# A change to a kernel

A Trainium2 kernel in raw Bass. Each change is traced through the code before it is run; then its result is given, and at the end why.

## The inputs

From the reference program:

~~~python
D_MODEL = 1024
BATCH = 1
SEQ = 1024
DEPTH = 1
DEC_BATCH = 1
DEC_SEQ = 32
PAST_LEN = 2048
CHUNK = 64
Q_BLOCK = 128
EPS = 1e-6
SB_HEADS = 8
SB_DIM = 64
SB_W = SB_HEADS * SB_DIM
MLA_HEADS = 8
MLA_NOPE = 64
MLA_ROPE = 32
MLA_V = 64
Q_RANK = 384
KV_RANK = 256
ROPE_THETA = 10000.0
MLA_W = MLA_HEADS * MLA_V
MIX_W = SB_W + MLA_W
SPLITS = (SB_W, 2 * SB_W, 3 * SB_W, 3 * SB_W + Q_RANK, 3 * SB_W + Q_RANK + KV_RANK)
IN_COLS = 3 * SB_W + Q_RANK + KV_RANK + MLA_ROPE
N_GROUPS = 4
EXP_PER_GROUP = 8
N_EXPERTS = N_GROUPS * EXP_PER_GROUP
TOP_K = 2
D_EXPERT = 256
kernel_name = 'streaming_hybrid_sb_mla_hmoe'
_drawn_inputs = setup_inputs
def setup_inputs(seed: int = 0) -> dict:
    key = jax.random.key(seed)
    ks = iter(jax.random.split(key, 48))
    f32 = jnp.float32
    def nrm(shape, scale=1.0):
        return jax.random.normal(next(ks), shape, f32) * scale
    def gain(n):
        return 1.0 + nrm((DEPTH, n), 0.05)
    D = D_MODEL
    return {
        'x_prompt': nrm((BATCH, SEQ, D)),
        'x_sample': nrm((DEC_BATCH, DEC_SEQ, D)),
        'cache_sb_k': nrm((DEPTH, DEC_BATCH, PAST_LEN, SB_HEADS, SB_DIM)),
        'cache_sb_v': nrm((DEPTH, DEC_BATCH, PAST_LEN, SB_HEADS, SB_DIM)),
        'cache_mla_ckv': nrm((DEPTH, DEC_BATCH, PAST_LEN, KV_RANK)),
        'cache_mla_kpe': nrm((DEPTH, DEC_BATCH, PAST_LEN, MLA_ROPE)),
        'c_prompt': nrm((BATCH, D)),
        'c_sample': nrm((DEC_BATCH, D)),
        'w_ada': nrm((DEPTH, D, 6 * D), 0.5 * D ** -0.5),
        'b_ada': nrm((DEPTH, 6 * D), 0.02),
        'g_mix': gain(D),
        'w_in': nrm((DEPTH, D, IN_COLS), D ** -0.5),
        'g_sb_q': gain(SB_DIM),
        'g_sb_k': gain(SB_DIM),
        'g_qa': gain(Q_RANK),
        'w_qb': nrm((DEPTH, Q_RANK, MLA_HEADS * (MLA_NOPE + MLA_ROPE)), Q_RANK ** -0.5),
        'g_kva': gain(KV_RANK),
        'w_kvb': nrm((DEPTH, KV_RANK, MLA_HEADS * (MLA_NOPE + MLA_V)), KV_RANK ** -0.5),
        'g_mq_nope': gain(MLA_NOPE),
        'g_mk_nope': gain(MLA_NOPE),
        'g_mq_pe': gain(MLA_ROPE),
        'g_mk_pe': gain(MLA_ROPE),
        'w_out': nrm((DEPTH, MIX_W, D), MIX_W ** -0.5),
        'g_ffn': gain(D),
        'w_rg': nrm((DEPTH, D, N_GROUPS), D ** -0.5),
        'b_rg': nrm((DEPTH, N_GROUPS), 0.01),
        'w_re': nrm((DEPTH, D, N_EXPERTS), D ** -0.5),
        'b_re': nrm((DEPTH, N_EXPERTS), 0.01),
        'w_gate': nrm((DEPTH, N_EXPERTS, D, D_EXPERT), D ** -0.5),
        'w_up': nrm((DEPTH, N_EXPERTS, D, D_EXPERT), D ** -0.5),
        'w_down': nrm((DEPTH, N_EXPERTS, D_EXPERT, D), D_EXPERT ** -0.5),
    }
def setup_inputs(seed=0):
    import zlib
    import numpy as np
    out = dict(_drawn_inputs(seed))
    spreads = {}
    factors = {'cache_sb_k': 5.928,
     'cache_mla_ckv': 5.691,
     'cache_mla_kpe': 8.0,
     'g_sb_q': 8.0,
     'g_qa': 8.0,
     'w_qb': 2.675,
     'g_mq_nope': 8.0,
     'g_mk_nope': 8.0,
     'g_mq_pe': 8.0,
     'g_ffn': 3.109,
     'b_rg': 8.0,
     'b_re': 8.0}
    for name, (base, spread) in spreads.items():
        noise = np.random.default_rng([zlib.crc32(name.encode()), seed]).standard_normal(out[name].shape)
        drawn = base * np.exp(spread * noise) if base else spread * noise
        out[name] = __import__('jax').numpy.asarray(drawn.astype(out[name].dtype))
    for name, factor in factors.items():
        out[name] = (out[name] * factor).astype(out[name].dtype)
    return out
~~~

## The kernel

This version passes the check below. Parts that the changes do not touch are left out, as marked.

~~~python
from contextlib import ExitStack
import numpy as np
import concourse.bass as bass
from concourse import mybir
F32 = mybir.dt.float32
BF16 = mybir.dt.bfloat16
U32 = mybir.dt.uint32
I32 = mybir.dt.int32
ALU = mybir.AluOpType
ACT = mybir.ActivationFunctionType
AX = mybir.AxisListType
P = 128
D = 1024
KD = D // P
SEQ, DEC, PAST = 1024, 32, 2048
PT = SEQ // P
NT = PT + 1
TOK = SEQ + DEC
SBH, SBD = 8, 64
MH, NOPE, ROPE, MV = 8, 64, 32, 64
MK = NOPE + ROPE
QR, KR = 384, 256
SBW = SBH * SBD
INC = 3 * SBW + QR + KR + ROPE
EPS = 1e-6
NEG = -1e30
NG, EPG, NE, DE = 4, 8, 32, 256
SB_SCALE = SBD ** -0.5
MLA_SCALE = MK ** -0.5
PTILES = PAST // P
SKEYS = PAST + DEC
# ... lines 32 to 34 left out
ROWS = {}
# ... lines 36 to 62 left out
    def sb(self, name, shape, dt=F32):
        t = self.stack.enter_context(self.nc.sbuf_tensor(name, shape, dt))
        return t
    def ps(self, name, shape, dt=F32):
# ... lines 67 to 79 left out
def phase_a(nc, io, g):
    with ExitStack() as stack:
# ... lines 82 to 85 left out
        CT = 512 // P
# ... lines 87 to 186 left out
        def _(dve):
# ... lines 188 to 211 left out
            for j in range(BLOCKS):
                at = j * CT
# ... lines 214 to 222 left out
def phase_b(nc, io, g):
    with ExitStack() as stack:
        m = Memory(nc, stack)
        x, x_in, st, U = g.x, g.x_in, g.st, g.U
        xstat, xrms, xrec, xn_done, ht_mm = g.xstat, g.xrms, g.xrec, g.xn_done, g.ht_mm
        hT = m.sb("b_hT", [P, KD, P])
        sq = m.sb("b_sq", [P, D])
        qk = m.sb("b_qk", [P, 2 * SBH, SBD])
        qlat = m.sb("b_qlat", [P, QR])
        qlatT = m.sb("b_qlatT", [P, QR // P, P])
        ckvT = m.sb("b_ckvT", [P, KR // P, P])
        kpe = m.sb("b_kpe", [P, 2 * ROPE])
        qf = m.sb("b_qf", [P, MH, MK])
        kf = m.sb("b_kf", [P, MH, MK])
        qsT = m.sb("b_qsT", [P, 4, P])
        ksT = m.sb("b_ksT", [P, 4, P])
        qmT = m.sb("b_qmT", [MK, MH, P])
        rot = m.sb("b_rot", [P, MH, ROPE])
        sth = m.sb("b_sth", [P, 48])
        ckv = g.ckv_new
        U2 = m.ps("b_U2", [P, 512])
        UL = m.ps("b_UL", [P, 2, 512])
        TA, TB, X = (m.ps(n, [P, 512]) for n in ("b_TA", "b_TB", "b_X"))
# ... lines 246 to 254 left out
        row = {n: g.rows[:, a:b] for n, (a, b) in ROWS.items()}
        def last(i):
            return isinstance(i, int) and i == PT
        def width(i):
            return DEC if last(i) else P
        def tiles(engine, body, steps=None):
# ... lines 261 to 263 left out
                steps.straight()
            with engine.Fori(1, PT - 1) as i:
                if steps:
                    steps.enter(i - 1, per)
                body(i)
# ... lines 269 to 275 stand in the diff
                T = width(i)
                sp.wait_ge(e0, i + 1)
                sp.dma_start(g.qs_dram[:, :, bass.ds(i * P, T)].rearrange("a p t -> p a t"),
                             qsT[:, :, 0:T]).then_inc(st_qs, 16)
# ... lines 280 to 321 stand in the diff
            def transposes(dst, src, w, n, T, sem, wait):
                for s, v in wait:
                    pe.wait_ge(s, v)
                for j in range(n):
                    end = nc.tensor.transpose(dst[0:w, j * P:j * P + T], src(j), g.ident[0:T, 0:T])
                end.then_inc(sem, 1)
            def hT_of(i):
                T = width(i)
                pe.wait_ge(xn_done, i + 1)
                for k in range(KD):
                    end = nc.tensor.transpose(U[k // 4][:, (k % 4) * P:(k % 4) * P + T],
                                               x[0:T, k * P:(k + 1) * P], g.ident[0:T, 0:T])
                end.then_inc(ht_mm, 1)
            def project(dst, c0, c1, T, sem, follow=False):
                for k in range(KD):
                    if follow:
                        pe.wait_ge(ht_first, k + 1)
                    end = nc.tensor.matmul(dst[0:T, 0:c1 - c0], lhsT=hT[:, k, 0:T], rhs=g.w_in[:, k, c0:c1],
# ... lines 340 to 352 stand in the diff
                T = width(i)
                if part == 0:
                    pe.wait_ge(qk_norm, i + 1)
                    transposes(TA, lambda j: pairs(0)(j)[0:T], P, 4, T, r0, [(latTa_done, i + 1)])
                    transposes(TB, lambda j: pairs(SBH)(j)[0:T], P, 4, T, r1, [(kv_evac, i + 1)])
                    pe.wait_ge(mla_norm, i + 1)
                    transposes(X, lambda j: qf[0:T, j, :], MK, 4, T, r2, [(kv_evac, i + 1)])
                elif part == 1:
                    transposes(TA, lambda j: qf[0:T, 4 + j, :], MK, 4, T, r3, [(e0, i + 1)])
                    transposes(TB, lambda j: kf[0:T, j, :], MK, 4, T, r4, [(e1, i + 1)])
                    transposes(X, lambda j: kf[0:T, 4 + j, :], MK, 4, T, r5, [(e2, i + 1)])
            def body(i):
                T, first = width(i), isinstance(i, int) and i == 0
                if not first:
                    pe.wait_ge(ht_done, i)
# ... lines 368 to 391 stand in the diff
                    pe.wait_ge(e4, i)
                for j in range(QR // P):
                    nc.tensor.transpose(TA[:, j * P:j * P + T], qlat[0:T, j * P:(j + 1) * P], g.ident[0:T, 0:T])
                for j in range(KR // P):
                    end = nc.tensor.transpose(TB[:, j * P:j * P + T], ckv[0:T, j * P:(j + 1) * P],
                                               g.ident[0:T, 0:T])
# ... lines 398 to 410 stand in the diff
                if first:
                    pe.wait_ge(g.w_qb_loaded, 16)
                for c in range(2):
                    for k in range(QR // P):
# ... lines 415 to 418 left out
                if not first:
                    pe.wait_ge(e5, i)
                else:
                    pe.wait_ge(g.w_kvb_loaded, 16)
                for c, dst in enumerate((X, TB)):
                    for k in range(KR // P):
                        end = nc.tensor.matmul(dst[0:T, :], lhsT=ckvT[:, k, 0:T],
# ... lines 426 to 434 stand in the diff
                T = width(i)
                act.wait_ge(x_in, 16 * i + 16)
                nc.scalar.activation(sq[0:T, :], x[0:T, :], ACT.Square, scale=D ** -0.5,
# ... lines 438 to 464 stand in the diff
                nc.scalar.activation(sq[0:T, 0:QR], UL[0:T, 0, 0:QR], ACT.Square, scale=QR ** -0.5,
                                     accum_out=st[0:T, 2:3])
                nc.scalar.activation(sq[0:T, QR:QR + KR], UL[0:T, 1, 0:KR], ACT.Square, scale=KR ** -0.5,
                                     accum_out=st[0:T, 3:4])
                nc.scalar.activation(sq[0:T, QR + KR:QR + KR + ROPE], UL[0:T, 1, KR:KR + ROPE], ACT.Square,
                                     scale=ROPE ** -0.5, accum_out=st[0:T, 4:5]).then_inc(lat_sq, 1)
                act.wait_ge(lat_sq, i + 1)
                nc.scalar.activation(st[0:T, 5:8], st[0:T, 2:5], ACT.Sqrt, bias=g.eps[0:T]).then_inc(lat_rms, 1)
                if not first:
# ... lines 474 to 489 stand in the diff
                                     scale=SBD ** -0.5).then_inc(qk_sq, 1)
                act.wait_ge(latT_mm, i + 1)
                nc.scalar.activation(ckvT[:, :, 0:T], TB[:, 0:KR].rearrange("p (j t) -> p j t", t=P)[:, :, 0:T],
                                     ACT.Copy).then_inc(latTb_done, 1)
# ... lines 494 to 504 stand in the diff
                act.wait_ge(kv_mm, i + 1)
                for c, src in enumerate((X, TB)):
                    heads = src[0:T, :].rearrange("p (h n) -> p h n", n=NOPE + MV)
                    nc.scalar.activation(kf[0:T, 4 * c:4 * c + 4, 0:NOPE], heads[:, :, 0:NOPE], ACT.Copy)
                    end = nc.scalar.activation(
                        g.v_m[0:T, i, c * 256:(c + 1) * 256].rearrange("p (h n) -> p h n", n=MV),
                        heads[:, :, NOPE:], ACT.Copy)
                end.then_inc(kv_evac, 1)
# ... lines 513 to 520 stand in the diff
            rope_c = lambda i, T: g.rope[0:T, i, 0:ROPE]
            rope_s = lambda i, T: g.rope[0:T, i, ROPE:2 * ROPE]
            def xn_of(i):
                T = width(i)
                dve.wait_ge(xrms, i + 1)
                nc.vector.reciprocal(st[0:T, 0:1], st[0:T, 1:2]).then_inc(xrec, 1)
                dve.wait_ge(xrec, i + 1)
                nc.vector.tensor_scalar(x[0:T, :], x[0:T, :], st[0:T, 0:1], None, ALU.mult).then_inc(xn_done, 1)
            def hT_of(i):
# ... lines 530 to 536 stand in the diff
                        end.then_inc(ht_first, 1)
                if not (isinstance(i, int) and i == 0):
                    end.then_inc(ht_done, 1)
            def back(i, part):
                T = width(i)
                if part == 0:
                    dve.wait_ge(r0, i + 1)
                    if not (isinstance(i, int) and i == 0):
                        dve.wait_ge(st_qs, 16 * i)
                    nc.vector.tensor_copy(qsT[:, :, 0:T], TA[:, :].rearrange("p (j t) -> p j t", t=P)[:, :, 0:T]
                                          ).then_inc(e0, 1)
                else:
                    dve.wait_ge(r3, i + 1)
                    if not (isinstance(i, int) and i == 0):
                        dve.wait_ge(st_qm, 16 * i)
                    nc.vector.tensor_copy(qmT[:, 4:8, 0:T],
                                          TA[0:MK, :].rearrange("p (j t) -> p j t", t=P)[:, :, 0:T]
                                          ).then_inc(e3, 1)
            def spread(ap, heads, width, T):
                return ap.unsqueeze(2).broadcast_to([T, heads, width])
            def body(i):
                T, first = width(i), isinstance(i, int) and i == 0
# ... lines 559 to 563 left out
                nc.vector.scalar_tensor_tensor(qlat[0:T, :], UL[0:T, 0, 0:QR], st[0:T, 5:6], row["g_qa"][0:T],
                                               ALU.mult, ALU.mult)
                nc.vector.scalar_tensor_tensor(ckv[0:T, :], UL[0:T, 1, 0:KR], st[0:T, 6:7], row["g_kva"][0:T],
                                               ALU.mult, ALU.mult).then_inc(lat_norm, 1)
# ... lines 568 to 571 left out
                swapped = kpe[0:T, 0:ROPE].rearrange("p (a b) -> p a b", a=2)[:, ::-1, :]
# ... lines 573 to 580 left out
                dve.wait_ge(latT_mm, i + 1)
                nc.vector.tensor_copy(qlatT[:, :, 0:T], TA[:, 0:QR].rearrange("p (j t) -> p j t", t=P)[:, :, 0:T]
                                      ).then_inc(latTa_done, 1)
                dve.wait_ge(qk_sq, i + 1)
                nc.vector.tensor_reduce(sth[0:T, 0:16], sq[0:T, :].rearrange("p (h d) -> p h d", d=SBD), AX.X,
                                        ALU.add).then_inc(qk_red, 1)
                dve.wait_ge(qk_rms, i + 1)
                step(nc.vector.reciprocal(sth[0:T, 16:32], sth[0:T, 16:32]))
                step(nc.vector.tensor_tensor(qk[0:T], qk[0:T], spread(sth[0:T, 16:32], 16, SBD, T), ALU.mult))
                for a, name in ((0, "g_sb_q"), (SBH, "g_sb_k")):
                    end = nc.vector.tensor_tensor(
# ... lines 592 to 600 stand in the diff
                sqh = sq[0:T, 0:768].rearrange("p (h d) -> p h d", d=MK)
                nc.vector.tensor_reduce(sth[0:T, 0:8], sqh[:, :, 0:NOPE], AX.X, ALU.add)
                step(nc.vector.tensor_reduce(sth[0:T, 16:24], sqh[:, :, NOPE:], AX.X, ALU.add))
                dve.wait_ge(kv_evac, i + 1)
                kn = sq[0:T, 0:512].rearrange("p (h d) -> p h d", d=NOPE)
# ... lines 606 to 608 left out
                nc.vector.tensor_scalar(sth[0:T, 16:24], sth[0:T, 16:24], 1.0 / ROPE, None, ALU.mult
                                        ).then_inc(mla_red, 1)
                dve.wait_ge(mla_rms, i + 1)
# ... lines 612 to 618 left out
                gain = lambda name, w: row[name][0:T].unsqueeze(1).broadcast_to([T, MH, w])
                nc.vector.tensor_tensor(qf[0:T, :, 0:NOPE], qf[0:T, :, 0:NOPE], gain("g_mq_nope", NOPE), ALU.mult)
                nc.vector.tensor_tensor(kf[0:T, :, 0:NOPE], kf[0:T, :, 0:NOPE], gain("g_mk_nope", NOPE), ALU.mult)
                nc.vector.tensor_copy(kf[0:T, :, NOPE:],
                                      kpe[0:T, ROPE:2 * ROPE].unsqueeze(1).broadcast_to([T, MH, ROPE]))
                step(nc.vector.tensor_tensor(qf[0:T, :, NOPE:], qf[0:T, :, NOPE:], gain("g_mq_pe", ROPE), ALU.mult))
                half = ROPE // 2
                for a, b in ((0, half), (half, 0)):
                    end = nc.vector.tensor_tensor(
                        rot[0:T, :, a:a + half], qf[0:T, :, NOPE + b:NOPE + b + half],
                        rope_s(i, T)[:, a:a + half].unsqueeze(1).broadcast_to([T, MH, half]), ALU.mult)
                step(end)
                step(nc.vector.tensor_tensor(qf[0:T, :, NOPE:], qf[0:T, :, NOPE:],
# ... lines 632 to 641 stand in the diff
        ROWG = P // DEC
        z = m.sb("c_z", [P, 4, SKEYS])
        v_s = m.sb("c_v", [P, PTILES, SBW])
        ckv_s = g.key_region[:].rearrange("p (t n) -> p t n", n=KR)
        work = g.work
        kc, cc = g.kc, g.cc
        kT4 = work[:, 0:1024].rearrange("p (b j n) -> p b j n", b=2, j=4)
        kf = work[:, 1024:2560].rearrange("p (b h n) -> p b h n", b=2, h=MH)
        kTm = work[0:MK, 2560:3584].rearrange("p (h n) -> p h n", h=MH)
        sq = work[:, 3584:4096].rearrange("p (h n) -> p h n", h=MH)
# ... lines 652 to 667 left out
        S, M = (m.ps(n, [P, 512]) for n in ("c_S", "c_M"))
        wa_in = m.sems("c_wa_in0 c_wa_in1")
        sum_mm, sum_out, mod_mm, mod_done = m.sems("c_sum_mm c_sum_out c_mod_mm c_mod_done")
        A, B, C, DB, E, F = (m.ps(n, [P, 512]) for n in ("c_A", "c_B", "c_C", "c_D", "c_E", "c_F"))
# ... lines 672 to 679 left out
        gain = g.rows[:, slice(*ROWS["g_mk_nope"])]
        w_nope = g.w_kvb[:].rearrange("p k (h n) -> p k h n", n=NOPE + MV)
        def tiles(engine, parts, steps=None, per=0):
            def step(j, b):
                for lag, part in parts:
                    if not isinstance(j, int) or 0 <= 2 * j + b - lag < PTILES:
                        part(j * 2 + (b - lag), (b - lag) % 2, j + (b - lag) // 2)
# ... lines 687 to 719 left out
            def body(t, b, n):
                rows = bass.ds(t * P, P)
                if later(t, 1):
                    sp.wait_ge(t1b, t - 1)
                    sp.dma_start(cc[:, b], io["cache_mla_ckv"][rows, :]).then_inc(cc_in[b], 16)
                    sp.wait_ge(kn_done, t - 1)
                sp.dma_start(pc[:, b], io["cache_mla_kpe"][rows, :]).then_inc(pc_in[b], 16)
                sp.dma_start(v_s[:, bass.ds(t, 1), :], io["cache_sb_v"][rows, :].unsqueeze(1)).then_inc(v_in, 16)
                if later(t, 1):
                    sp.wait_ge(sum_mm, t - 1)
                sp.dma_start(wa[:, b], w_ada[:, :, bass.ds(8 * ACOLS + t * ACOLS, ACOLS)]).then_inc(wa_in[b], 16)
                if later(t, 1):
                    sp.wait_ge(t1a, t - 1)
                    sp.dma_start(kc[:, b], io["cache_sb_k"][rows, :]).then_inc(kc_in[b], 16)
# ... lines 734 to 968 left out
        def _(dve):
# ... lines 970 to 993 left out
            def modulation(t, b, n):
                CT = ACOLS // P
# ... lines 996 to 1061 left out
def phase_e(nc, io, g):
    with ExitStack() as stack:
# ... lines 1064 to 1076 left out
        T = [m.ps(n, [P, 512]) for n in ("e_TA", "e_TB")]
# ... lines 1078 to 1115 left out
        def _(pool):
# ... lines 1117 to 1128 left out
            def scale(n):
                t, p = UNITS[n]
                W = (t + 1) * P
# ... lines 1132 to 1269 left out
            def out(n):
                t, p = UNITS[n]
                act.wait_ge(pvs_mm, n + 1)
                nc.scalar.activation(g.oT[:, p, t * P:(t + 1) * P], OS[:, 0:P], ACT.Copy).then_inc(os_out, 1)
                act.wait_ge(pvm_mm, n + 1)
                nc.scalar.activation(g.oT[:, PAIRS + p, t * P:(t + 1) * P], OM[:, 0:P], ACT.Copy).then_inc(om_out, 1)
# ... lines 1276 to 1327 left out
def phase_fr(nc, io, g):
    with ExitStack() as stack:
        m = Memory(nc, stack)
        ORDER = [0, PT] + list(range(1, PT))
        GW = 8
        wo = g.wo
        wr = m.sb("f_wr", [P, KD, GW + NE])
        bias = m.sb("f_bias", [P, GW + NE])
# ... lines 1336 to 1343 left out
        st = m.sb("f_st", [P, 2, 4])
# ... lines 1345 to 1356 left out
        top = m.sb("f_top", [P, 2, 2])
# ... lines 1358 to 1364 left out
        at = m.sb("f_at", [P, 2])
# ... lines 1366 to 1380 left out
        B = m.ps("f_B", [P, D])
        R = m.ps("f_R", [P, 512])
        K = m.ps("f_K", [P, 512])
        w_in = g.wo_in
        x_in = m.sems("f_x_in0 f_x_in1")
# ... lines 1386 to 1457 left out
            def spread(s):
                _, col = SPREADS[s]
                earlier = [r for r in range(s) if BANKS[r] is BANKS[s]]
                if earlier:
                    pe.wait_ge(row_act if earlier[-1] % 2 else row_dve, earlier[-1] // 2 + 1)
                for k in range(KD):
                    end = nc.tensor.transpose(BANKS[s][:, k * P:(k + 1) * P],
                                              col[:, k:k + 1].broadcast_to([P, P]), g.ident[:])
                end.then_inc(row_mm, 1)
# ... lines 1467 to 1471 left out
            def project(n, c, ks):
                i, T, side = tile(n)
                for k in ks:
                    end = nc.tensor.matmul(C[n % 2][:, c * 512:(c + 1) * 512], lhsT=g.oT[:, k, i * P:(i + 1) * P],
                                           rhs=wo[:, k, c * 512:(c + 1) * 512], start=k == 0, stop=k == KD - 1)
                return end
# ... lines 1478 to 1742 left out
def phase_g(nc, io, g):
    with ExitStack() as stack:
        m = Memory(nc, stack)
        FT = DE // P
# ... lines 1747 to 1764 left out
        hT = m.sb("g_hT", [P, 2, FT, P])
        y = m.sb("g_y", [P, 2, D])
        X = m.ps("g_X", [P, D])
# ... lines 1768 to 1779 left out
        def long_lists(engine, body, with_expert=False):
# ... lines 1781 to 2044 left out
def program(nc, io):
    USED.clear()
    g = Shared()
    with ExitStack() as stack:
# ... lines 2049 to 2054 left out
        g.ident = m.sb("ident", [P, P])
# ... lines 2056 to 2060 left out
        g.eps = m.sb("eps", [P, 1])
# ... lines 2062 to 2072 left out
        g.kT_m = g.first_region[0:MK, :].rearrange("p (h t) -> p h t", h=MH)
        g.wo = g.first_region[:, 0:KD * D].rearrange("p (k n) -> p k n", k=KD)
        g.wo_in = [nc.alloc_semaphore("wo_in0"), nc.alloc_semaphore("wo_in1")]
# ... lines 2076 to 2089 left out
                g.st = m.sb("st", [P, 8])
# ... lines 2091 to 2135 left out
        mixed.close()
        for b in range(FIXED, 6):
            weight_slot(b)
        phase_g(nc, io, g)
def rope_table():
# ... lines 2141 to 2147 stand in the diff
    return np.ascontiguousarray(t.reshape(NT, P, 2 * ROPE).transpose(1, 0, 2))
def kernel(**inputs):
    import concourse.bacc as bacc
    from concourse.bass_utils import run_bass_kernel_spmd
    nc = bacc.Bacc("TRN2", target_bir_lowering=False, num_devices=1)
# ... lines 2153 to 2156 left out
    arrays, io = {}, {}
# ... lines 2158 to 2161 left out
        io[name] = nc.dram_tensor(name, a.shape, mybir.dt.from_np(a.dtype), kind="ExternalInput").ap()
    arrays["rope"] = rope_table()
    io["rope"] = nc.dram_tensor("rope", arrays["rope"].shape, F32, kind="ExternalInput").ap()
# ... lines 2165 to 2168 left out
    for name, shape, _ in outs:
        io[name] = nc.dram_tensor(name, shape, F32, kind="ExternalOutput").ap()
# ... lines 2171 to 2175 left out
        np.asarray(r.results[0][name]).reshape(shape) for name, _, shape in outs)
~~~

## The check

Each version is built for the chip and then run in the instruction-level simulator with its race detector on. The run must end, and the outputs must be finite and agree with the reference within bounds. A version can fail by a data race, a semaphore race, a deadlock, NaN or inf, wrong values, a read of memory that it has not written, or a refusal by the build. The simulator fills memory that was never written with NaN and refuses most reads of bytes that still belong to an earlier tile.

## Change 1, to the kernel above

~~~diff
--- before.py
+++ after.py
@@ -269,7 +269,10 @@
             if steps:
                 steps.leave(PT - 2)
             body(PT - 1)
-            body(PT)
+        PAIR = 2 * SBD
+        qk4 = qk[:].rearrange("p h d -> p (h d)")[:, 0:2 * PAIR]
+        by_pair = lambda ap: ap.rearrange("p (h j t) -> p h j t", h=2, t=DEC)
+        of_heads = lambda ap: ap.rearrange("p (j h) t -> p h j t", h=2)
         @block.sync
         def _(sp):
             def queries_out(i):
@@ -280,42 +283,54 @@
                 sp.wait_ge(e1, i + 1)
                 sp.dma_start(g.ks_dram[:, :, bass.ds(i * P, T)].rearrange("a p t -> p a t"),
                              ksT[:, :, 0:T]).then_inc(st_ks, 16)
-                sp.wait_ge(e3, i + 1)
+                if not last(i):
+                    sp.wait_ge(e3, i + 1)
                 sp.wait_ge(e2, i + 1)
                 sp.dma_start(g.qm_dram[:, :, bass.ds(i * P, T)].rearrange("h p t -> p h t"),
                              qmT[:, :, 0:T]).then_inc(st_qm, 16)
             def out(name, i):
-                return io[name + "_s"] if last(i) else io[name + "_p"][bass.ds(i * P, P), :]
+                return io[name + "_p"][bass.ds(i * P, P), :]
             def body(i):
-                T = width(i)
-                if not last(i):
-                    sp.wait_ge(ht_mm, i + 1)
-                    if last(i + 1):
-                        sp.dma_start(x[0:DEC, :], io["x_sample"]).then_inc(x_in, 16)
-                    else:
-                        sp.dma_start(x[:], io["x_prompt"][bass.ds((i + 1) * P, P), :]).then_inc(x_in, 16)
+                sp.wait_ge(ht_mm, i + 1)
+                if last(i + 1):
+                    sp.dma_start(x[0:DEC, :], io["x_sample"]).then_inc(x_in, 16)
+                else:
+                    sp.dma_start(x[:], io["x_prompt"][bass.ds((i + 1) * P, P), :]).then_inc(x_in, 16)
                 sp.wait_ge(kpe_done, i + 1)
-                sp.dma_start(out("o_ckv", i), ckv[0:T, :]).then_inc(st_ckv, 16)
-                sp.dma_start(out("o_kpe", i), kpe[0:T, ROPE:2 * ROPE]).then_inc(st_kpe, 16)
+                sp.dma_start(out("o_ckv", i), ckv[:]).then_inc(st_ckv, 16)
+                sp.dma_start(out("o_kpe", i), kpe[:, ROPE:2 * ROPE]).then_inc(st_kpe, 16)
                 if not (isinstance(i, int) and i == 0):
                     queries_out(i - 1)
                 sp.wait_ge(qk_norm, i + 1)
-                sp.dma_start(out("o_k", i), qk[0:T, SBH:, :].rearrange("p h d -> p (h d)")).then_inc(st_k, 16)
+                sp.dma_start(out("o_k", i), qk[:, SBH:, :].rearrange("p h d -> p (h d)")).then_inc(st_k, 16)
                 sp.wait_ge(v_evac, i + 1)
-                sp.dma_start(out("o_v", i), g.v_sb[0:T, i, :]).then_inc(st_v, 16)
+                sp.dma_start(out("o_v", i), g.v_sb[:, i, :]).then_inc(st_v, 16)
+            def sample():
+                sp.wait_ge(kpe_done, NT)
+                sp.dma_start(io["o_ckv_s"], ckv[0:DEC, :]).then_inc(st_ckv, 16)
+                sp.dma_start(io["o_kpe_s"], kpe[0:DEC, ROPE:2 * ROPE]).then_inc(st_kpe, 16)
+                queries_out(PT - 1)
+                sp.wait_ge(qk_norm, NT)
+                for j in range(SBH // 2):
+                    sp.dma_start(io["o_k_s"][:, j * PAIR:(j + 1) * PAIR], qk4[j * DEC:(j + 1) * DEC, PAIR:]
+                                 ).then_inc(st_k, 16)
+                sp.wait_ge(v_evac, NT)
+                sp.dma_start(io["o_v_s"], g.v_sb[0:DEC, PT, :]).then_inc(st_v, 16)
             w_in = io["w_in"].rearrange("(k p) n -> p k n", p=P)
             for loaded, (c0, c1) in list(zip(g.w_in_loaded, W_IN_PARTS))[2:]:
                 sp.dma_start(g.w_in[:, :, c0:c1], w_in[:, :, c0:c1]).then_inc(loaded, 16)
             sp.dma_start(g.w_qb[:], io["w_qb"].rearrange("(k p) n -> p k n", p=P)).then_inc(g.w_qb_loaded, 16)
             sp.dma_start(g.w_kvb[:], io["w_kvb"].rearrange("(k p) n -> p k n", p=P)).then_inc(g.w_kvb_loaded, 16)
             tiles(sp, body)
+            sample()
             for t in range(2):
                 rows = slice(t * P, (t + 1) * P)
                 sp.dma_start(g.cc[:, t], io["cache_mla_ckv"][rows, :]).then_inc(g.cc_in[t], 16)
                 sp.dma_start(g.kc[:, t], io["cache_sb_k"][rows, :]).then_inc(g.kc_in[t], 16)
             queries_out(PT)
-            for s in (st_ckv, st_kpe, st_v, st_k, st_qs, st_ks, st_qm):
+            for s in (st_ckv, st_kpe, st_v, st_qs, st_ks, st_qm):
                 sp.wait_ge(s, 16 * NT)
+            sp.wait_ge(st_k, 16 * (NT + SBH // 2 - 1))
         @block.tensor
         def _(pe):
             in_lat, in_q, in_k, in_v = g.w_in_loaded
@@ -340,13 +355,6 @@
                                             start=k == 0, stop=k == KD - 1)
                 if sem is not None:
                     end.then_inc(sem, 1)
-            def side_by_side(k0, k1):
-                for k in range(k0, k1):
-                    for r, dst, c0, c1 in ((0, UL[:, 0, :], 3 * SBW, 3 * SBW + QR), (32, U[0], 0, SBW),
-                                           (64, U[1], SBW, 2 * SBW), (96, U2, 2 * SBW, 3 * SBW)):
-                        end = nc.tensor.matmul(dst[r:r + DEC, 0:c1 - c0], lhsT=hT[:, k, 0:DEC], rhs=g.w_in[:, k, c0:c1],
-                                               start=k == 0, stop=k == KD - 1, tile_position=(0, r))
-                return end
             def pairs(first_head):
                 return lambda j: qk[:, first_head + 2 * j:first_head + 2 * j + 2, :].rearrange("p h d -> p (h d)")
             def back(i, part):
@@ -368,24 +376,18 @@
                     pe.wait_ge(qm_evac, i)
                 if first:
                     pe.wait_ge(in_lat, 16)
-                if last(i):
-                    pe.wait_ge(v_evac, i)
-                    side_by_side(0, KD).then_inc(side_mm, 1)
-                else:
-                    project(UL[:, 0, :], 3 * SBW, 3 * SBW + QR, T, None, first)
+                project(UL[:, 0, :], 3 * SBW, 3 * SBW + QR, T, None, first)
                 project(UL[:, 1, :], 3 * SBW + QR, INC, T, lat_mm)
                 if not first:
                     back(i - 1, 0)
                 if first:
                     pe.wait_ge(in_q, 16)
-                if not last(i):
-                    project(U[0], 0, SBW, T, q_mm)
+                project(U[0], 0, SBW, T, q_mm)
                 if not first:
                     back(i - 1, 1)
                 else:
                     pe.wait_ge(in_k, 16)
-                if not last(i):
-                    project(U[1], SBW, 2 * SBW, T, k_mm)
+                project(U[1], SBW, 2 * SBW, T, k_mm)
                 pe.wait_ge(lat_norm, i + 1)
                 if not first:
                     pe.wait_ge(e3, i)
@@ -398,13 +400,11 @@
                 end.then_inc(latT_mm, 1)
                 if first:
                     pe.wait_ge(in_v, 16)
-                elif not last(i):
+                else:
                     pe.wait_ge(v_evac, i)
-                if not last(i):
-                    project(U2, 2 * SBW, 3 * SBW, T, v_mm)
-                if not last(i):
-                    pe.wait_ge(qk_evac, i + 1)
-                    hT_of(i + 1)
+                project(U2, 2 * SBW, 3 * SBW, T, v_mm)
+                pe.wait_ge(qk_evac, i + 1)
+                hT_of(i + 1)
                 pe.wait_ge(latTa_done, i + 1)
                 pe.wait_ge(latTb_done, i + 1)
                 pe.wait_ge(kpe_done, i + 1)
@@ -426,9 +426,63 @@
                                                 rhs=g.w_kvb[:, k, c * 512:(c + 1) * 512], start=k == 0,
                                                 stop=k == KR // P - 1)
                 end.then_inc(kv_mm, 1)
+            def sample():
+                turn = lambda dst, src: nc.tensor.transpose(dst, src, g.ident[0:src.shape[0], 0:src.shape[0]])
+                pe.wait_ge(ht_done, PT)
+                pe.wait_ge(qm_evac, PT)
+                pe.wait_ge(v_evac, PT)
+                at = 2 * SBW
+                beside = ((UL[:, 0, :], 3 * SBW, QR), (U2, at, SBW // 2), (U2, at + SBW // 2, SBW // 2),
+                          (U[1], 3 * SBW + QR, KR))
+                for k in range(KD):
+                    flags = dict(start=k == 0, stop=k == KD - 1)
+                    qk_cols = g.w_in[:, k, 0:2 * SBW].rearrange("p (a n) -> p a n", a=2)
+                    for j in range(4):
+                        nc.tensor.matmul(U[0][j * DEC:(j + 1) * DEC, 0:2 * PAIR], lhsT=hT[:, k, 0:DEC],
+                                         rhs=qk_cols[:, :, j * PAIR:(j + 1) * PAIR], tile_position=(0, j * DEC), **flags)
+                    for j, (dst, c0, w) in enumerate(beside):
+                        nc.tensor.matmul(dst[j * DEC:(j + 1) * DEC, 0:w], lhsT=hT[:, k, 0:DEC],
+                                         rhs=g.w_in[:, k, c0:c0 + w], tile_position=(0, j * DEC), **flags)
+                for k in range(KD):
+                    end = nc.tensor.matmul(UL[:, 1, 0:ROPE], lhsT=hT[:, k, :], rhs=g.w_in[:, k, INC - ROPE:],
+                                           start=k == 0, stop=k == KD - 1)
+                end.then_inc(side_mm, 1)
+                back(PT - 1, 0)
+                pe.wait_ge(lat_norm, NT)
+                for j in range(QR // P):
+                    turn(U[1][:, j * DEC:(j + 1) * DEC], qlat[0:DEC, j * P:(j + 1) * P])
+                for j in range(KR // P):
+                    end = turn(U[1][:, P + j * DEC:P + (j + 1) * DEC], ckv[0:DEC, j * P:(j + 1) * P])
+                end.then_inc(latT_mm, 1)
+                back(PT - 1, 1)
+                pe.wait_ge(latTa_done, NT)
+                for k in range(QR // P):
+                    for j in range(4):
+                        nc.tensor.matmul(UL[j * DEC:(j + 1) * DEC, 0, 0:2 * MK], lhsT=qlatT[:, k, 0:DEC],
+                                         rhs=g.w_qb[:, k, j * 2 * MK:(j + 1) * 2 * MK], start=k == 0,
+                                         stop=k == QR // P - 1, tile_position=(0, j * DEC))
+                nope = g.w_kvb[:].rearrange("p k (h n) -> p k h n", n=NOPE + MV)
+                pe.wait_ge(kpe_done, NT)
+                for k in range(KR // P):
+                    for j in range(4):
+                        end = nc.tensor.matmul(UL[j * DEC:(j + 1) * DEC, 1, 0:2 * NOPE], lhsT=ckvT[:, k, 0:DEC],
+                                               rhs=nope[:, k, 2 * j:2 * j + 2, 0:NOPE], start=k == 0,
+                                               stop=k == KR // P - 1, tile_position=(0, j * DEC))
+                end.then_inc(kv_mm, 1)
+                pe.wait_ge(qk_norm, NT)
+                turn(U[0][:, 0:P], qk4[:, 0:PAIR]).then_inc(r0, 1)
+                pe.wait_ge(v_evac, NT)
+                turn(U2[:, 0:P], qk4[:, PAIR:]).then_inc(r1, 1)
+                pe.wait_ge(mla_norm, NT)
+                for h in range(2):
+                    end = turn(U[1][0:MK, h * P:(h + 1) * P], qf[:, h, :])
+                end.then_inc(r2, 1)
+                pe.wait_ge(e3, PT)
+                for h in range(2):
+                    end = turn(TA[0:MK, h * P:(h + 1) * P], kf[:, h, :])
+                end.then_inc(r4, 1)
             tiles(pe, body)
-            back(PT, 0)
-            back(PT, 1)
+            sample()
         @block.scalar
         def _(act):
             def x_stats(i):
@@ -438,27 +492,29 @@
                                      accum_out=st[0:T, 0:1]).then_inc(xstat, 1)
                 act.wait_ge(xstat, i + 1)
                 nc.scalar.activation(st[0:T, 1:2], st[0:T, 0:1], ACT.Sqrt, bias=g.eps[0:T]).then_inc(xrms, 1)
-            def back(i):
+            def back(i, parts=(0, 1)):
                 T = width(i)
                 cols = bass.ds(i * P, T)
-                act.wait_ge(r1, i + 1)
-                if not (isinstance(i, int) and i == 0):
-                    act.wait_ge(st_ks, 16 * i)
-                nc.scalar.activation(ksT[:, :, 0:T], TB[:, :].rearrange("p (j t) -> p j t", t=P)[:, :, 0:T],
-                                     ACT.Copy).then_inc(e1, 1)
-                act.wait_ge(r2, i + 1)
-                if not (isinstance(i, int) and i == 0):
-                    act.wait_ge(st_qm, 16 * i)
-                nc.scalar.activation(qmT[:, 0:4, 0:T], X[0:MK, :].rearrange("p (j t) -> p j t", t=P)[:, :, 0:T],
-                                     ACT.Copy).then_inc(e2, 1)
-                act.wait_ge(r4, i + 1)
-                nc.scalar.activation(g.kT_m[:, 0:4, cols],
-                                     TB[0:MK, :].rearrange("p (j t) -> p j t", t=P)[:, :, 0:T],
-                                     ACT.Copy).then_inc(e4, 1)
-                act.wait_ge(r5, i + 1)
-                nc.scalar.activation(g.kT_m[:, 4:8, cols],
-                                     X[0:MK, :].rearrange("p (j t) -> p j t", t=P)[:, :, 0:T],
-                                     ACT.Copy).then_inc(e5, 1)
+                if 0 in parts:
+                    act.wait_ge(r1, i + 1)
+                    if not (isinstance(i, int) and i == 0):
+                        act.wait_ge(st_ks, 16 * i)
+                    nc.scalar.activation(ksT[:, :, 0:T], TB[:, :].rearrange("p (j t) -> p j t", t=P)[:, :, 0:T],
+                                         ACT.Copy).then_inc(e1, 1)
+                    act.wait_ge(r2, i + 1)
+                    if not (isinstance(i, int) and i == 0):
+                        act.wait_ge(st_qm, 16 * i)
+                    nc.scalar.activation(qmT[:, 0:4, 0:T], X[0:MK, :].rearrange("p (j t) -> p j t", t=P)[:, :, 0:T],
+                                         ACT.Copy).then_inc(e2, 1)
+                if 1 in parts:
+                    act.wait_ge(r4, i + 1)
+                    nc.scalar.activation(g.kT_m[:, 0:4, cols],
+                                         TB[0:MK, :].rearrange("p (j t) -> p j t", t=P)[:, :, 0:T],
+                                         ACT.Copy).then_inc(e4, 1)
+                    act.wait_ge(r5, i + 1)
+                    nc.scalar.activation(g.kT_m[:, 4:8, cols],
+                                         X[0:MK, :].rearrange("p (j t) -> p j t", t=P)[:, :, 0:T],
+                                         ACT.Copy).then_inc(e5, 1)
             def body(i):
                 T, first = width(i), isinstance(i, int) and i == 0
                 act.wait_ge(lat_mm, i + 1)
@@ -474,16 +530,11 @@
                     back(i - 1)
                 if not first:
                     act.wait_ge(st_k, 16 * i)
-                if last(i):
-                    act.wait_ge(side_mm, 1)
-                else:
-                    act.wait_ge(q_mm, i + 1)
-                rq, rk, rv = (32, 64, 96) if last(i) else (0, 0, 0)
-                nc.scalar.activation(qk[0:T, 0:SBH, :], U[0][rq:rq + T, :].rearrange("p (h d) -> p h d", d=SBD),
+                act.wait_ge(q_mm, i + 1)
+                nc.scalar.activation(qk[0:T, 0:SBH, :], U[0][0:T, :].rearrange("p (h d) -> p h d", d=SBD),
                                      ACT.Copy)
-                if not last(i):
-                    act.wait_ge(k_mm, i + 1)
-                nc.scalar.activation(qk[0:T, SBH:, :], U[1][rk:rk + T, :].rearrange("p (h d) -> p h d", d=SBD),
+                act.wait_ge(k_mm, i + 1)
+                nc.scalar.activation(qk[0:T, SBH:, :], U[1][0:T, :].rearrange("p (h d) -> p h d", d=SBD),
                                      ACT.Copy).then_inc(qk_evac, 1)
                 act.wait_ge(qk_evac, i + 1)
                 nc.scalar.activation(sq[0:T, :], qk[0:T, :, :].rearrange("p h d -> p (h d)"), ACT.Square,
@@ -494,11 +545,9 @@
                 act.wait_ge(qk_red, i + 1)
                 nc.scalar.activation(sth[0:T, 16:32], sth[0:T, 0:16], ACT.Sqrt, bias=g.eps[0:T]
                                      ).then_inc(qk_rms, 1)
-                if not last(i):
-                    x_stats(i + 1)
-                if not last(i):
-                    act.wait_ge(v_mm, i + 1)
-                nc.scalar.activation(g.v_sb[0:T, i, :], U2[rv:rv + T, :], ACT.Copy).then_inc(v_evac, 1)
+                x_stats(i + 1)
+                act.wait_ge(v_mm, i + 1)
+                nc.scalar.activation(g.v_sb[0:T, i, :], U2[0:T, :], ACT.Copy).then_inc(v_evac, 1)
                 act.wait_ge(qmla_mm, i + 1)
                 nc.scalar.activation(qf[0:T, :, :].rearrange("p h d -> p (h d)").rearrange("p (c n) -> p c n", c=2),
                                      UL[0:T, :, 0:QR], ACT.Copy).then_inc(qm_evac, 1)
@@ -513,8 +562,44 @@
                 act.wait_ge(mla_red, i + 1)
                 nc.scalar.activation(sth[0:T, 24:48], sth[0:T, 0:24], ACT.Sqrt, bias=g.eps[0:T]
                                      ).then_inc(mla_rms, 1)
+            def sample():
+                act.wait_ge(side_mm, 1)
+                nc.scalar.activation(sq[0:DEC, 0:QR], UL[0:DEC, 0, 0:QR], ACT.Square, scale=QR ** -0.5,
+                                     accum_out=st[0:DEC, 2:3])
+                nc.scalar.activation(sq[P - DEC:P, QR:QR + KR], U[1][P - DEC:P, 0:KR], ACT.Square, scale=KR ** -0.5,
+                                     accum_out=st[P - DEC:P, 3:4])
+                nc.scalar.activation(sq[:, QR + KR:QR + KR + ROPE], UL[:, 1, 0:ROPE], ACT.Square, scale=ROPE ** -0.5,
+                                     accum_out=st[:, 4:5]).then_inc(lat_sq, 1)
+                act.wait_ge(lat_sq, NT)
+                nc.scalar.activation(st[:, 5:8], st[:, 2:5], ACT.Sqrt, bias=g.eps[:]).then_inc(lat_rms, 1)
+                back(PT - 1, (0,))
+                act.wait_ge(st_k, 16 * PT)
+                nc.scalar.activation(qk4, U[0][:, 0:2 * PAIR], ACT.Copy).then_inc(qk_evac, 1)
+                act.wait_ge(qk_evac, NT)
+                nc.scalar.activation(sq[:, 0:2 * PAIR], qk4, ACT.Square, scale=SBD ** -0.5).then_inc(qk_sq, 1)
+                for h, r in ((0, DEC), (1, 2 * DEC)):
+                    end = nc.scalar.activation(g.v_sb[0:DEC, PT, h * SBW // 2:(h + 1) * SBW // 2],
+                                               U2[r:r + DEC, 0:SBW // 2], ACT.Copy)
+                end.then_inc(v_evac, 1)
+                act.wait_ge(qk_red, NT)
+                nc.scalar.activation(sth[:, 16:20], sth[:, 0:4], ACT.Sqrt, bias=g.eps[:]).then_inc(qk_rms, 1)
+                back(PT - 1, (1,))
+                act.wait_ge(kv_mm, NT)
+                nc.scalar.activation(qf[:, 0:2, :], UL[:, 0, 0:2 * MK].rearrange("p (h d) -> p h d", d=MK), ACT.Copy)
+                nc.scalar.activation(kf[:, 0:2, 0:NOPE], UL[:, 1, 0:2 * NOPE].rearrange("p (h d) -> p h d", d=NOPE),
+                                     ACT.Copy).then_inc(kv_evac, 1)
+                act.wait_ge(mla_red, NT)
+                nc.scalar.activation(sth[:, 24:30], sth[:, 0:6], ACT.Sqrt, bias=g.eps[:]).then_inc(mla_rms, 1)
+                act.wait_ge(r1, NT)
+                act.wait_ge(st_ks, 16 * PT)
+                nc.scalar.activation(ksT[:, :, 0:DEC], U2[:, 0:P].rearrange("p (j t) -> p j t", t=DEC), ACT.Copy
+                                     ).then_inc(e1, 1)
+                act.wait_ge(r2, NT)
+                act.wait_ge(st_qm, 16 * PT)
+                nc.scalar.activation(of_heads(qmT[:, :, 0:DEC]), by_pair(U[1][0:MK, 0:2 * P]), ACT.Copy
+                                     ).then_inc(e2, 1)
             tiles(act, body)
-            back(PT)
+            sample()
         @block.vector
         def _(dve):
             step = Steps(dve, dve_step)
@@ -530,7 +615,11 @@
                 T, b = width(i), 1 if last(i) else 0
                 dve.wait_ge(ht_mm, i + 1)
                 for k in range(KD):
-                    end = nc.vector.tensor_scalar(hT[:, k, 0:T], U[k // 4][:, (k % 4) * P:(k % 4) * P + T],
+                    dst, src = hT[:, k, 0:T], U[k // 4][:, (k % 4) * P:(k % 4) * P + T]
+                    if last(i):
+                        dst = hT[:, k, :].rearrange("p (r t) -> p r t", t=DEC)
+                        src = src.unsqueeze(1).broadcast_to([P, P // DEC, DEC])
+                    end = nc.vector.tensor_scalar(dst, src,
                                                    g.scale_a[:, k, b:b + 1], g.modT[:, k, b:b + 1],
                                                    ALU.mult, ALU.add)
                     if isinstance(i, int) and i == 0:
@@ -592,9 +681,8 @@
                         qk[0:T, a:a + SBH, :], qk[0:T, a:a + SBH, :],
                         row[name][0:T].unsqueeze(1).broadcast_to([T, SBH, SBD]), ALU.mult)
                 end.then_inc(qk_norm, 1)
-                if not last(i):
-                    xn_of(i + 1)
-                    hT_of(i + 1)
+                xn_of(i + 1)
+                hT_of(i + 1)
                 dve.wait_ge(qm_evac, i + 1)
                 step(nc.vector.tensor_tensor(sq[0:T, 0:768], qf[0:T].rearrange("p h d -> p (h d)"),
                                              qf[0:T].rearrange("p h d -> p (h d)"), ALU.mult))
@@ -632,10 +720,80 @@
                                              rope_c(i, T).unsqueeze(1).broadcast_to([T, MH, ROPE]), ALU.mult))
                 nc.vector.tensor_tensor(qf[0:T, :, NOPE:], qf[0:T, :, NOPE:], rot[0:T], ALU.add
                                         ).then_inc(mla_norm, 1)
+            def sample():
+                dve.wait_ge(lat_rms, NT)
+                step(nc.vector.reciprocal(st[:, 5:8], st[:, 5:8]))
+                dve.wait_ge(st_ckv, 16 * PT)
+                dve.wait_ge(st_kpe, 16 * PT)
+                top = slice(P - DEC, P)
+                nc.vector.scalar_tensor_tensor(qlat[0:DEC, :], UL[0:DEC, 0, 0:QR], st[0:DEC, 5:6], row["g_qa"][0:DEC],
+                                               ALU.mult, ALU.mult)
+                nc.vector.scalar_tensor_tensor(ckv[0:DEC, :], U[1][top, 0:KR], st[top, 6:7], row["g_kva"][top],
+                                               ALU.mult, ALU.mult).then_inc(lat_norm, 1)
+                back(PT - 1, 0)
+                dve.wait_ge(latT_mm, NT)
+                nc.vector.tensor_copy(qlatT[:, :, 0:DEC], U[1][:, 0:QR // P * DEC].rearrange("p (j t) -> p j t", t=DEC))
+                nc.vector.tensor_copy(ckvT[:, :, 0:DEC],
+                                      U[1][:, P:P + KR // P * DEC].rearrange("p (j t) -> p j t", t=DEC)
+                                      ).then_inc(latTa_done, 1)
+                step(nc.vector.scalar_tensor_tensor(kpe[:, 0:ROPE], UL[:, 1, 0:ROPE], st[:, 7:8], row["g_mk_pe"],
+                                                    ALU.mult, ALU.mult))
+                swapped = kpe[:, 0:ROPE].rearrange("p (a b) -> p a b", a=2)[:, ::-1, :]
+                nc.vector.tensor_tensor(rot[:, 0, :].rearrange("p (a b) -> p a b", a=2), swapped,
+                                        rope_s(PT, P).rearrange("p (a b) -> p a b", a=2), ALU.mult)
+                step(nc.vector.tensor_tensor(rot[:, 1, :], kpe[:, 0:ROPE], rope_c(PT, P), ALU.mult))
+                nc.vector.tensor_tensor(kpe[:, ROPE:2 * ROPE], rot[:, 0, :], rot[:, 1, :], ALU.add
+                                        ).then_inc(kpe_done, 1)
+                dve.wait_ge(qk_sq, NT)
+                nc.vector.tensor_reduce(sth[:, 0:4], sq[:, 0:2 * PAIR].rearrange("p (h d) -> p h d", d=SBD), AX.X,
+                                        ALU.add).then_inc(qk_red, 1)
+                dve.wait_ge(qk_rms, NT)
+                step(nc.vector.reciprocal(sth[:, 16:20], sth[:, 16:20]))
+                heads = qk[:, 0:4, :]
+                step(nc.vector.tensor_tensor(heads, heads, spread(sth[:, 16:20], 4, SBD, P), ALU.mult))
+                for a, name in ((0, "g_sb_q"), (2, "g_sb_k")):
+                    end = nc.vector.tensor_tensor(heads[:, a:a + 2], heads[:, a:a + 2],
+                                                  row[name].unsqueeze(1).broadcast_to([P, 2, SBD]), ALU.mult)
+                end.then_inc(qk_norm, 1)
+                back(PT - 1, 1)
+                dve.wait_ge(kv_evac, NT)
+                q2, k2 = qf[:, 0:2, :], kf[:, 0:2, :]
+                qq = sq[:, 0:2 * MK].rearrange("p (h d) -> p h d", d=MK)
+                kk = sq[:, 2 * MK:2 * MK + 2 * NOPE].rearrange("p (h d) -> p h d", d=NOPE)
+                nc.vector.tensor_tensor(qq, q2, q2, ALU.mult)
+                step(nc.vector.tensor_tensor(kk, k2[:, :, 0:NOPE], k2[:, :, 0:NOPE], ALU.mult))
+                nc.vector.tensor_reduce(sth[:, 0:2], qq[:, :, 0:NOPE], AX.X, ALU.add)
+                nc.vector.tensor_reduce(sth[:, 4:6], qq[:, :, NOPE:], AX.X, ALU.add)
+                step(nc.vector.tensor_reduce(sth[:, 2:4], kk, AX.X, ALU.add))
+                nc.vector.tensor_scalar(sth[:, 0:4], sth[:, 0:4], 1.0 / NOPE, None, ALU.mult)
+                nc.vector.tensor_scalar(sth[:, 4:6], sth[:, 4:6], 1.0 / ROPE, None, ALU.mult).then_inc(mla_red, 1)
+                dve.wait_ge(mla_rms, NT)
+                step(nc.vector.reciprocal(sth[:, 24:30], sth[:, 24:30]))
+                rms = lambda c, w: spread(sth[:, 24 + c:26 + c], 2, w, P)
+                gain = lambda name, w: row[name].unsqueeze(1).broadcast_to([P, 2, w])
+                qn, qp, kn = q2[:, :, 0:NOPE], q2[:, :, NOPE:], k2[:, :, 0:NOPE]
+                nc.vector.tensor_tensor(qp, qp, rms(4, ROPE), ALU.mult)
+                nc.vector.tensor_tensor(qn, qn, rms(0, NOPE), ALU.mult)
+                step(nc.vector.tensor_tensor(kn, kn, rms(2, NOPE), ALU.mult))
+                nc.vector.tensor_tensor(qp, qp, gain("g_mq_pe", ROPE), ALU.mult)
+                nc.vector.tensor_tensor(qn, qn, gain("g_mq_nope", NOPE), ALU.mult)
+                step(nc.vector.tensor_tensor(kn, kn, gain("g_mk_nope", NOPE), ALU.mult))
+                half = ROPE // 2
+                for a, b in ((0, half), (half, 0)):
+                    nc.vector.tensor_tensor(rot[:, 0:2, a:a + half], qp[:, :, b:b + half],
+                                            rope_s(PT, P)[:, a:a + half].unsqueeze(1).broadcast_to([P, 2, half]), ALU.mult)
+                step(nc.vector.tensor_copy(k2[:, :, NOPE:], kpe[:, ROPE:2 * ROPE].unsqueeze(1).broadcast_to([P, 2, ROPE])))
+                step(nc.vector.tensor_tensor(qp, qp, rope_c(PT, P).unsqueeze(1).broadcast_to([P, 2, ROPE]), ALU.mult))
+                nc.vector.tensor_tensor(qp, qp, rot[:, 0:2, :], ALU.add).then_inc(mla_norm, 1)
+                dve.wait_ge(r0, NT)
+                dve.wait_ge(st_qs, 16 * PT)
+                nc.vector.tensor_copy(qsT[:, :, 0:DEC], U[0][:, 0:P].rearrange("p (j t) -> p j t", t=DEC)
+                                      ).then_inc(e0, 1)
+                dve.wait_ge(r4, NT)
+                nc.vector.tensor_copy(of_heads(g.kT_m[:, :, SEQ:TOK]), by_pair(TA[0:MK, 0:2 * P]))
             hT_of(0)
             tiles(dve, body, step)
-            back(PT, 0)
-            back(PT, 1)
+            sample()
 def phase_cd(nc, io, g):
     with ExitStack() as stack:
         m = Memory(nc, stack)
@@ -2141,7 +2299,7 @@
     inv = np.float32(10000.0) ** (-np.arange(0, ROPE, 2, dtype=np.float32) / np.float32(ROPE))
     pos = np.zeros(NT * P, np.float32)
     pos[:SEQ] = np.arange(SEQ)
-    pos[SEQ:TOK] = PAST + np.arange(DEC)
+    pos[SEQ:] = PAST + np.arange(P) % DEC
     ang = pos[:, None] * inv[None, :].astype(np.float32)
     c, s = np.cos(ang), np.sin(ang)
     t = np.concatenate([c, c, -s, s], axis=1).astype(np.float32)
~~~

### Trace

1. The hunks in order.
   - `tiles` loses `body(PT)`, and `qk4`, `by_pair` and `of_heads` are added.
   - SP: `e3` is skipped for the last tile, and `sample()` makes four `o_k_s` DMAs. The final `st_k` count becomes `16 * (NT + SBH // 2 - 1)`.
   - PE: `side_by_side` goes. `sample()` uses U[0], U[1], U2, UL and TA with column tiles at 0/32/64/96.
   - ACT: `back` is split by `parts`, and `sample()` is added.
   - DVE: `hT_of` replicates the last tile four times, and `sample()` is added.
   - `rope_table`: rows SEQ onward repeat every 32.

2. Prompt trips. On trip 7, SP loads `x_sample`, since `last(8)` holds. ACT runs `x_stats(8)`, and DVE runs `xn_of(8)` and `hT_of(8)`. `ht_done` is raised for i = 1..8, so it reaches 8. PE's `pe.wait_ge(ht_done, PT)` needs 8 and is met.

3. Replicated hT. `hT[:, k, :]` viewed as (4, 32) takes the 32 columns of U[k // 4] by broadcast, so all 128 columns hold sample tokens four times. `lhsT=hT[:, k, :]` then gives the rope columns on all partitions of UL[:, 1, 0:32]. No stale tile-7 column remains.

4. Do the interleaved groups clear each other's bits? The Trainium skill (PSUM) makes `first_mm` clear one bank over the 32-partition quadrants written. U[0] has four groups, one per quadrant. UL bank 0 has quadrant 0, U2 has quadrants 1 and 2, and U[1] has quadrant 3. UL bank 1 runs after that loop, alone. All share row tile 0. No two groups open at once share a bank and quadrant.

5. Column arithmetic. `qk_cols[:, :, j*128:(j+1)*128]` gives 2 × 128 = 256 columns: q heads 2j and 2j+1, then the same k heads. V is two 256-column halves on rows 32 and 64, which ACT moves to `v_sb[0:32]` at 0:256 and 256:512. KR uses c0 = 3*SBW + QR, on row 96. Rope is INC - 32. All columns are covered.

6. Latent norm. ACT writes `st[0:32, 2]`, `st[96:128, 3]` and `st[:, 4]`, then takes the root of all of `st[:, 2:5]`. Are the other rows unwritten? Tile 7 wrote these columns on 128 partitions, so they are finite sums of squares and stay unused. The ckv product reads U[1], `st` and the gain row, all from partition 96, and writes `ckv[0:32]`. `st_ckv >= 128` covers the output DMA still reading `ckv`.

7. Does the order of waits close a cycle?
   - PE: side matmuls, `back(7,0)`, `lat_norm` 9, transposes (`latT_mm` 9), `back(7,1)`, `latTa_done` 9, `kpe_done` 9, `kv_mm` 9, `qk_norm` 9, `v_evac` 9, `mla_norm` 9, `e3` 8.
   - DVE: `lat_rms` 9, `lat_norm` 9, r0 8, `latT_mm` 9, `latTa_done` 9, `kpe_done` 9, `qk_sq` 9, `qk_norm` 9, r3 8, `kv_evac` 9, `mla_norm` 9, r0 9, r4 9.
   - ACT: `side_mm`, `lat_rms`, r1 and r2 at 8, `qk_sq`, `v_evac`, `qk_red`, r4 and r5 at 8, `kv_mm` 9, `kv_evac`, `mla_red`, r1 9, r2 9.
   
   `back(7,1)` on PE needs e0, e1 and e2 at 8. DVE and ACT issue those before anything that needs `back(7,1)`. `qk_sq` needs `st_k` 128, which comes from SP's trip 7. SP in `sample()` takes `kpe_done` 9, then `queries_out(7)` with e3 8, raised by DVE after `qk_norm` 9, which does not depend on that SP step. No cycle forms.

8. Semaphore totals. `st_k` gets 8 prompt DMAs and 4 sample ones, so 192; the wait is 16 * (9 + 3) = 192. e0, e1 and e2 reach 9. e3 stays at 8 and its last wait is skipped. `lat_mm`, `latTb_done` and `qm_evac` stop at 8, and no remaining wait asks for 9.

9. Bank sharing and overwrites.
   - U[1]: ACT and DVE finish reading before `lat_norm`, which PE awaits before the latent transposes. DVE's copies end before `latTa_done`, awaited before the `qf` transposes.
   - UL bank 0: the `qlat` read precedes `latTa_done`, awaited before the w_qb matmuls.
   - UL bank 1: the kpe read precedes `kpe_done`, awaited before the key matmuls.
   - U[0]: ACT's evacuation precedes `qk_norm`. U2: `v_evac`. TA: `e3`.
   
   Each reuse has its own closing wait.

10. SBUF reuse. ACT overwrites `qk4` after r1 8 and `st_k` 128, so both the transposes and the DMA have finished with it. ACT writes `qf` and `kf` after `kv_mm` 9, which PE raises after `back(7,1)`. `qlatT` and `ckvT` are rewritten after `latT_mm` 9, later than tile 7's matmuls in PE order. `sq` is rewritten after `mla_red` 8. `ksT`, `qsT` and `qmT` wait for store counts of 128.

11. DVE chains. The Trainium skill (VectorE) says DRAIN does not make same-engine read-after-write safe, so each dependent pair needs a wait or an explicit drain between; in these chains it is a step. The two `rot` writes: the second is stepped before the add. The reduces: the last is stepped before the scaling. rms and gain: the third of each three is stepped. The `rot` reads of `qp` and the `k2` copy are stepped before `qp` is overwritten. `sth` slots 24:26, 26:28 and 28:30 match q nope, k nope and q rope.

12. Head mapping. w_qb columns j*192 hold heads 2j and 2j+1. The transposed columns are h*128 + j*32 + t, and `by_pair` splits them as (h, j, t). `of_heads` maps head 2j+h, so both sides agree. Keys use `nope[:, k, 2*j:2*j+2]` with the same mapping into kT_m columns SEQ:TOK.

13. Rope. `pos[SEQ:]` has 128 entries, PAST + p % 32, matching replicated tokens; the reads at `rope_c(PT, P)` are real table rows.

14. Removed write. `g.v_m[0:T, PT, ...]` for the sample is no longer written. Does a later phase read it? Its readers are left out. The printed `ckv = g.ckv_new` and the latent view `ckv_s` suggest that the sample's values come from the latents, but the deciding lines are not shown.

15. Legality. GpSimd and DMA touch no PSUM here. DVE's PSUM outputs are none, and its products take one PSUM input. Matmul outputs start at 0/32/64/96. Outputs with 2-D shape against 3-D moving operands agree in element count, 256 and 128.

16. Weighing. The riskiest new access is the reuse of U[1] for the latents, their transposes and then q; `lat_norm` and `latTa_done` close it. The remaining doubt is the unseen reader of `v_m` at slot PT. The printed lines give no failure, so a pass is forecast.

Verdict before the run: it passes the check (chance of passing: 80 in 100).

### Result

The version passed the check. It also gave the right result on a Trainium2 chip.

## Why change 1 passed

A near version failed with a data race:

~~~text
RaceCondition: Single-core race (core 0)
WRITE(b_qk) without proper synchronization with prior op READ(b_qk) which is PE instruction #792, but this WRITE is only synchronized with PE instructions through #791.
Prior Instruction I-728 :  PE Matmult wait:S[latTa_done]>=8 out=[dt.float32@b_TA_set:[[512, 128], [1, 128]]] in=[dt.float32@ident_set:[[128, 128], [1, 128]], dt.float32@b_qk_set:[[1024, 128], [1, 128]]] start_tensor_calc=True stop_tensor_calc=True is_transpose=True tile_size=(128, 128) tile_position=(0, 0) 
[cut]
~~~

From that version to this one (the hunks that bear on the fault; 5 others are left out):

~~~diff
--- before.py
+++ after.py
@@ -493,25 +493,27 @@
                 act.wait_ge(xstat, i + 1)
                 nc.scalar.activation(st[0:T, 1:2], st[0:T, 0:1], ACT.Sqrt, bias=g.eps[0:T]).then_inc(xrms, 1)
-            def back(i):
+            def back(i, parts=(0, 1)):
                 T = width(i)
                 cols = bass.ds(i * P, T)
-                act.wait_ge(r1, i + 1)
-                if not (isinstance(i, int) and i == 0):
-                    act.wait_ge(st_ks, 16 * i)
-                nc.scalar.activation(ksT[:, :, 0:T], TB[:, :].rearrange("p (j t) -> p j t", t=P)[:, :, 0:T],
-                                     ACT.Copy).then_inc(e1, 1)
-                act.wait_ge(r2, i + 1)
-                if not (isinstance(i, int) and i == 0):
-                    act.wait_ge(st_qm, 16 * i)
-                nc.scalar.activation(qmT[:, 0:4, 0:T], X[0:MK, :].rearrange("p (j t) -> p j t", t=P)[:, :, 0:T],
-                                     ACT.Copy).then_inc(e2, 1)
-                act.wait_ge(r4, i + 1)
-                nc.scalar.activation(g.kT_m[:, 0:4, cols],
-                                     TB[0:MK, :].rearrange("p (j t) -> p j t", t=P)[:, :, 0:T],
-                                     ACT.Copy).then_inc(e4, 1)
-                act.wait_ge(r5, i + 1)
-                nc.scalar.activation(g.kT_m[:, 4:8, cols],
-                                     X[0:MK, :].rearrange("p (j t) -> p j t", t=P)[:, :, 0:T],
-                                     ACT.Copy).then_inc(e5, 1)
+                if 0 in parts:
+                    act.wait_ge(r1, i + 1)
+                    if not (isinstance(i, int) and i == 0):
+                        act.wait_ge(st_ks, 16 * i)
+                    nc.scalar.activation(ksT[:, :, 0:T], TB[:, :].rearrange("p (j t) -> p j t", t=P)[:, :, 0:T],
+                                         ACT.Copy).then_inc(e1, 1)
+                    act.wait_ge(r2, i + 1)
+                    if not (isinstance(i, int) and i == 0):
+                        act.wait_ge(st_qm, 16 * i)
+                    nc.scalar.activation(qmT[:, 0:4, 0:T], X[0:MK, :].rearrange("p (j t) -> p j t", t=P)[:, :, 0:T],
+                                         ACT.Copy).then_inc(e2, 1)
+                if 1 in parts:
+                    act.wait_ge(r4, i + 1)
+                    nc.scalar.activation(g.kT_m[:, 0:4, cols],
+                                         TB[0:MK, :].rearrange("p (j t) -> p j t", t=P)[:, :, 0:T],
+                                         ACT.Copy).then_inc(e4, 1)
+                    act.wait_ge(r5, i + 1)
+                    nc.scalar.activation(g.kT_m[:, 4:8, cols],
+                                         X[0:MK, :].rearrange("p (j t) -> p j t", t=P)[:, :, 0:T],
+                                         ACT.Copy).then_inc(e5, 1)
             def body(i):
                 T, first = width(i), isinstance(i, int) and i == 0
@@ -571,4 +573,5 @@
                 act.wait_ge(lat_sq, NT)
                 nc.scalar.activation(st[:, 5:8], st[:, 2:5], ACT.Sqrt, bias=g.eps[:]).then_inc(lat_rms, 1)
+                back(PT - 1, (0,))
                 act.wait_ge(st_k, 16 * PT)
                 nc.scalar.activation(qk4, U[0][:, 0:2 * PAIR], ACT.Copy).then_inc(qk_evac, 1)
@@ -581,9 +584,9 @@
                 act.wait_ge(qk_red, NT)
                 nc.scalar.activation(sth[:, 16:20], sth[:, 0:4], ACT.Sqrt, bias=g.eps[:]).then_inc(qk_rms, 1)
+                back(PT - 1, (1,))
                 act.wait_ge(kv_mm, NT)
                 nc.scalar.activation(qf[:, 0:2, :], UL[:, 0, 0:2 * MK].rearrange("p (h d) -> p h d", d=MK), ACT.Copy)
                 nc.scalar.activation(kf[:, 0:2, 0:NOPE], UL[:, 1, 0:2 * NOPE].rearrange("p (h d) -> p h d", d=NOPE),
                                      ACT.Copy).then_inc(kv_evac, 1)
-                back(PT - 1)
                 act.wait_ge(mla_red, NT)
                 nc.scalar.activation(sth[:, 24:30], sth[:, 0:6], ACT.Sqrt, bias=g.eps[:]).then_inc(mla_rms, 1)
~~~

The place most easily broken is ACT's `nc.scalar.activation(qk4, U[0][:, 0:2 * PAIR], ACT.Copy)`. It overwrites `qk` for the sample, while PE's `back(PT - 1, 0)` still transposes tile 7's `qk` into TA and TB after `side_mm`.

In the near version that write followed `side_mm` and `st_k`; `back(PT - 1)`, which holds the wait on r1, came only after the sample's `kf` evacuation. The message names an unordered WRITE of `b_qk` against PE #792. The printed prior instruction, a transpose with `wait:S[latTa_done]>=8`, output `b_TA` and input `b_qk`, is the first transpose of `back(PT - 1, 0)`. PE #791 is then likely the matmul that raises `side_mm`; the writer's line is not printed.

`act.wait_ge(st_k, 16 * PT)` orders only the output DMA. The passing version splits `back` by `parts` and puts `back(PT - 1, (0,))` before the write. Its `act.wait_ge(r1, i + 1)` asks for 8, raised by the last TB transpose, and the Trainium skill (TensorE) states that matmuls complete in program order, so all eight reads of `qk` are done.

The deciding rule, from the message: a write must be synchronized with the earlier read.

The trace in hindsight. The forecast was right. Step 10 decided it: "ACT overwrites `qk4` after r1 8 and `st_k` 128", where r1 covers the transposes and `st_k` the DMA. Step 7 has the matching order, with r1 and r2 at 8 before `qk_sq`. Step 14 rested on left-out lines: whether a later phase reads `v_m` at slot PT was a guess from `ckv_s`. The check and the chip run show correct output without that write, which settles the doubt for these inputs. Step 16 named U[1] as the riskiest reuse, but the near version broke at `qk`.

To carry over. When a last tile is peeled into its own routine and the previous tile's trailing work is reordered, check that each engine overwriting a shared buffer first waits on a semaphore raised after the other engine's last read of it has completed; here the wait for the output DMA did not cover that read.
